# A change to a kernel

A Trainium2 kernel in raw Bass. Each change is traced through the code before it is run; then its result is given, and at the end why.

## The inputs

From the reference program:

~~~python
D_MODEL = 1024
BATCH = 1
SEQ = 512
DEPTH = 2
DEC_BATCH = 8
DEC_SEQ = 1
PAST_LEN = 1024
PAGE_SIZE = 128
HEAD_DIM = 64
A_HEADS = 4
A_KV_HEADS = 2
IDX_HEADS = 4
IDX_DIM = 64
TOPK_MAX = 256
B_HEADS = 4
C_HEADS = 4
D_HEADS = 4
D_GROUPS = 2
D_STATE = 128
D_CONV = 4
D_FF = 2816
FFN_CONV = 3
N_BRANCH = 4
ROPE_THETA = 10000.0
Q_BLOCK = 128
CHUNK = 128
EPS = 1e-6
NEG = -1e30
A_Q = A_HEADS * HEAD_DIM
A_KV = A_KV_HEADS * HEAD_DIM
A_IQ = IDX_HEADS * IDX_DIM
B_W = B_HEADS * HEAD_DIM
C_W = C_HEADS * HEAD_DIM
D_W = D_HEADS * HEAD_DIM
D_BC = D_GROUPS * D_STATE
D_CONV_CH = D_W + 2 * D_BC
IN_SPLITS = (A_Q, A_KV, A_KV, A_IQ, IDX_DIM, IDX_HEADS, B_W, B_W, B_W, C_W, C_W, C_W, C_HEADS, C_HEADS, C_W, D_W, D_CONV_CH, D_HEADS, N_BRANCH * D_MODEL)
IN_W = sum(IN_SPLITS)
kernel_name = 'hybrid_dsa_stickbreak_mlstm_ssd_convffn_step'
f32 = jnp.float32
~~~

The reference program's inputs, by name, type and shape:

~~~text
x_prompt: float32 [1, 512, 1024]
x_sample: float32 [8, 1, 1024]
cache_a_k: float32 [2, 80, 128, 2, 64]
cache_a_v: float32 [2, 80, 128, 2, 64]
cache_a_kidx: float32 [2, 80, 128, 64]
cache_b_k: float32 [2, 80, 128, 4, 64]
cache_b_v: float32 [2, 80, 128, 4, 64]
state_c_C: float32 [2, 8, 4, 64, 64]
state_c_n: float32 [2, 8, 4, 64]
state_c_m: float32 [2, 8, 4]
state_d_conv: float32 [2, 8, 3, 768]
state_d_ssm: float32 [2, 8, 4, 64, 128]
state_ffn_conv: float32 [2, 8, 2, 5632]
page_table: int32 [8, 8]
norm_mix_pre: float32 [2, 1024]
norm_mix_post: float32 [2, 1024]
w_in: float32 [2, 1024, 7760]
c_b_i: float32 [2, 4]
c_b_f: float32 [2, 4]
c_norm: float32 [2, 256]
d_conv_w: float32 [2, 4, 768]
d_conv_b: float32 [2, 768]
d_dt_bias: float32 [2, 4]
d_A_log: float32 [2, 4]
d_D: float32 [2, 4]
d_norm: float32 [2, 256]
w_br_a: float32 [2, 256, 1024]
w_br_b: float32 [2, 256, 1024]
w_br_c: float32 [2, 256, 1024]
w_br_d: float32 [2, 256, 1024]
w_out: float32 [2, 1024, 1024]
norm_ffn_pre: float32 [2, 1024]
norm_ffn_post: float32 [2, 1024]
ffn_up: float32 [2, 1024, 5632]
ffn_conv_w: float32 [2, 3, 5632]
ffn_conv_b: float32 [2, 5632]
ffn_down: float32 [2, 2816, 1024]
~~~

## The kernel

This version passes the check below. Parts that the changes do not touch are left out, as marked.

~~~python
import concourse.bass as bass
from concourse import mybir
from contextlib import ExitStack
L = 2
NPR = 512
NSM = 8
TOK = NPR + NSM
HALF = TOK // 2
DM = 1024
KD = DM // 128
DFF = 2816
JF = DFF // 128
NT = NPR // 128
PAGES = 8
PAST = 1024
POOL = 80
HD = 64
TOPK_P = 128
TOPK_S = 256
RING = 4
SLOT = 8 * 128
NEG = -1e30
TAKEN = -3e38
EPS = 1e-6
AQ, AK, AV, IQ, SM, BQ, BK, BV, CQ, CK, CV, CO, DZ, XX, XB, XC = (
    0, 2, 3, 4, 6, 7, 9, 11, 13, 15, 17, 19, 21, 23, 25, 27)
NPROJ = 29
IKD = 29
NF = 31
MERGED = 23
T_SM, T_AV, T_BV, T_CK, T_CV, T_XX, T_XB = -1, 0, 1, 3, 5, 7, 9
TO_TM = [(SM, T_SM), (AV, T_AV), (BV, T_BV), (BV + 1, T_BV + 1), (CK, T_CK), (CK + 1, T_CK + 1),
         (CV, T_CV), (CV + 1, T_CV + 1), (XX, T_XX), (XX + 1, T_XX + 1), (XB, T_XB), (XB + 1, T_XB + 1)]
V_NPRE, V_NPOST, V_FPRE, V_FPOST, V_CN, V_DN, V_DCW, V_DCB = 0, 8, 16, 24, 32, 34, 36, 60
V_FCW, V_FCB, V_D, V_BI, V_BFD, V_AL, V_SBI, V_SBF, V_SBD, V_SAL = 66, 198, 242, 244, 248, 256, 260, 262, 264, 266
NV = 268
S_N, S_M, S_DC, S_FC = 0, 16, 32, 176
NST = 880
C_ID, C_ONE, C_TRI, C_NTRI, C_NONE, C_PERM, C_DUP1, C_DUP2, C_BLK = (128 * i for i in range(9))
C_SEL = 1152
C_SELP = C_SEL + 512
C_SELS = C_SEL
C_AIW = C_SELP + 256
C_EM = C_AIW + 32
C_EB = C_EM + 8
C_SGN = C_EB + 32
C_EPS = C_SGN + 8
C_COS = C_EPS + 1
C_SIN = C_COS + TOK
NC_ = C_SIN + TOK
OFF = [0, 512, 896, 1152]
TRI_W = 1280
K_REC, V_REC = 512, 384
UPS = PAGES // 2
NU = NSM * UPS
class Signal:
    def __init__(self, sem, per):
        self.sem, self.per, self.n = sem, per, 0
    def nth(self, l, k):
        return self.sem, l * self.per + k + 1
    def all(self, l):
        return self.sem, (l + 1) * self.per
def trunk_kernel(nc, x_in, pages, consts, vecs, states, c_state, d_state, k_c, v_c,
                 w_proj, w_gate, w_br, w_out, w_up, w_down,
                 y_out, ka_o, va_o, ki_o, kb_o, vb_o, pc_o, pn_o, pm_o, dconv_o, dconv_s_o, pssm_o,
                 fconv_o, fconv_s_o, sc_o, sn_o, sm_o, sssm_o):
    f32 = mybir.dt.float32
    ALU = mybir.AluOpType
    ACT = mybir.ActivationFunctionType
    AX = mybir.AxisListType.X
    ctx = ExitStack()
    with ctx:
        def sb(name, shape, dt=f32):
            return ctx.enter_context(nc.sbuf_tensor(name, shape, dt))
        signals = []
        def sig(name, per):
            s = Signal(ctx.enter_context(nc.semaphore(name)), per)
            signals.append((name, s))
            return s
        X = sb("X", [128, KD, TOK])
        XN = sb("XN", [128, KD, TOK])
        F = sb("F", [128, NF, TOK])
        TM = sb("TM", [128, 11, NT, 128])
        R = sb("R", [128, RING, SLOT])
        S = sb("S", [128, 5, TOK])
        B1 = sb("B1", [128, TRI_W])
        B2 = sb("B2", [128, TRI_W])
        B3 = sb("B3", [128, TRI_W])
        K = sb("K", [128, NC_])
        V = sb("V", [128, L, NV])
        ST = sb("ST", [128, NST])
        CS = sb("CS", [128, 2, NSM, HD])
        HS = sb("HS", [128, 2, NSM, 128])
        PT = sb("PT", [1, NSM * PAGES], mybir.dt.int32)
        DO = sb("DO", [128, 6, 11])
        FO = sb("FO", [128, 2 * JF, 10])
        RT = sb("RT", [128, NT, 96])
        SMT = sb("SMT", [128, NT, 64])
        NEGA = sb("NEGA", [128, 8])
        SROW = sb("SROW", [128, 512])
        MR = sb("MR", [4, 512])
        ML = sb("ML", [4, 1])
        U4 = sb("U4", [128, NT])
        VU = sb("VU", [128, NT, HD])
        PST = sb("PST", [128, 386])
        M8 = sb("M8", [128, 8])
        MX = sb("MX", [128, 16])
        QI = sb("QI", [64, NSM, 32])
        QA = sb("QA", [128, NSM, 32])
        QB = sb("QB", [128, 2, NSM, 32])
        IWW = sb("IWW", [32, 8])
        DG = sb("DG", [32, 32])
        STM = S[0:8, 2:4, 0:512].rearrange("p a (c d) -> p a c d", d=128)
        SS = sb("SS", [128, 24, 16])
        OS = sb("OS", [128, 32])
        PS = ctx.enter_context(nc.psum_tensor("PS", [128, 8, 512], f32))
        def kc(col, n=128, p0=0, p1=128):
            return K[p0:p1, col:col + n]
        def pair(b):
            return PS[:, b:b + 2, 0:HALF]
        def halves(ap):
            return ap.rearrange("p (a t) -> p a t", a=2)
        ident = kc(C_ID)
        eps = K[:, C_EPS:C_EPS + 1]
        one = K[:, C_ONE:C_ONE + 1]
        loaded = sig("inputs_loaded", 0)
        pt_loaded = sig("page_table_loaded", 0)
        st_loaded = sig("states_loaded", 3 * 16)
        slot_full = [sig(f"slot{i}_full", 0) for i in range(RING)]
        tile_used = sig("tile_used", NPROJ + 2 * NU + 40 + 8 + 44 + 22)
        sq_ready = sig("squares_ready", 32)
        sq_added = sig("squares_added", 32)
        sum_ready = sig("sum_of_squares_ready", 4)
        root_ready = sig("root_ready", 4)
        norm_out = sig("norm_applied", 32)
        proj_out = sig("projection_copied", NPROJ)
        scaled = sig("queries_keys_scaled", 2)
        perm_done = sig("rotated_halves_ready", 7)
# ... lines 139 to 238 left out
        gl_done = sig("gelu_done", JF)
        h_ready = sig("hidden_ready", JF)
        dn_done = sig("down_chunk_done", 8)
        stored = sig("outputs_stored", 0)
        N_STORES = {0: 0}
        act_own = sig("act_own", 0)
        dve_own = sig("dve_own", 0)
        pool_own = sig("pool_own", 0)
        tiles_per = tile_used.per
        FIRST = {"proj": 0, "K": NPROJ, "V": NPROJ + NU, "gate": NPROJ + 2 * NU, "out": NPROJ + 2 * NU + 40,
                 "up": NPROJ + 2 * NU + 48, "down": NPROJ + 2 * NU + 92}
        full_at, at = [], [0] * RING
        for l in range(L):
            for n in range(tiles_per):
                cache = FIRST["K"] <= n < FIRST["gate"]
                at[(l * tiles_per + n) % RING] += 32 if cache else 16
                full_at.append(at[(l * tiles_per + n) % RING])
        def slot(l, n):
            return R[:, (l * tiles_per + n) % RING, :]
        def tile_done(l, n):
            return tile_used.nth(l, n)
        def full(l, n):
            m = l * tiles_per + n
            return slot_full[m % RING].sem, full_at[m]
        block = ctx.enter_context(nc.Block())
        @block.sync
        def _(sp):
            sp.dma_start(PT[:, :], pages).then_inc(pt_loaded.sem, 16)
            for dst, src in ((X[:, :, :], x_in), (K[:, :], consts), (V[:, :, :], vecs)):
                sp.dma_start(dst, src).then_inc(loaded.sem, 16)
            sp.wait_ge(pt_loaded.sem, 16)
            def room(l, n):
                m = l * tiles_per + n
                if m >= RING:
                    sp.wait_ge(tile_used.sem, m - RING + 1)
            def tile(l, n, src, width):
                room(l, n)
                sp.dma_start(slot(l, n)[:, 0:width], src).then_inc(full(l, n)[0], 16)
            for l in range(L):
                if l:
                    sp.wait_ge(stored.sem, N_STORES_UPTO[l - 1])
                sp.dma_start(ST[:, :], states[l]).then_inc(st_loaded.sem, 16)
                sp.dma_start(CS[:, :, :, :], c_state[l]).then_inc(st_loaded.sem, 16)
                sp.dma_start(HS[:, :, :, :], d_state[l]).then_inc(st_loaded.sem, 16)
                for c in range(NPROJ):
                    tile(l, c, w_proj[l, c], 1024)
                for what, rec, src in (("K", K_REC, k_c), ("V", V_REC, v_c)):
                    for u in range(NU):
                        n = FIRST[what] + u
                        room(l, n)
                        for j in range(2):
                            pg = sp.value_load(PT[0:1, 2 * u + j:2 * u + j + 1], min_val=0, max_val=POOL - 1)
                            sp.dma_start(slot(l, n)[:, rec * j:rec * (j + 1)],
                                         src[l, bass.ds(pg, 1)].rearrange("o p c -> (o p) c"))\
                              .then_inc(full(l, n)[0], 16)
                for d in range(KD):
                    for br in range(4):
                        tile(l, FIRST["gate"] + 5 * d + br, w_gate[l, 4 * d + br], 1024)
                    tile(l, FIRST["gate"] + 5 * d + 4, w_br[l, d], 1024)
                for d in range(KD):
                    tile(l, FIRST["out"] + d, w_out[l, d], 1024)
                for j in range(2 * JF):
                    tile(l, FIRST["up"] + j, w_up[l, j], 1024)
                for j in range(JF):
                    tile(l, FIRST["down"] + j, w_down[l, j], SLOT)
            sp.wait_ge(norm_out.sem, L * norm_out.per)
            sp.dma_start(y_out, X[:, :, :]).then_inc(stored.sem, 16)
            sp.wait_ge(stored.sem, N_STORES_UPTO[L])
        @block.tensor
        def _(pe):
            pe.wait_ge(loaded.sem, 48)
            mm = nc.tensor.matmul
            def dense(l, n, bank, rhs, blocks, first, last):
                pe.wait_ge(*full(l, n))
                w = slot(l, n)
                for k, r in enumerate(blocks):
                    for a in range(2):
                        i = mm(PS[:, bank + a, 0:HALF], w[:, k * 128:(k + 1) * 128],
                               rhs(r)[:, a * HALF:(a + 1) * HALF],
                               start=first and k == 0, stop=last and k == len(blocks) - 1)
                return i
            def used(l, n):
                pass
            def norm_sum(l, j):
                pe.wait_ge(*sq_added.nth(l, 8 * j + 7))
                for a in range(2):
                    i = mm(PS[:, 4 + a, 0:HALF], kc(C_ONE), S[:, 2, a * HALF:(a + 1) * HALF], start=True, stop=True)
                i.then_inc(sum_ready.sem, 1)
            def finish(i, s):
                i.then_inc(s.sem, 1)
            for l in range(L):
                norm_sum(l, 0)
                for c in range(NPROJ):
                    pe.wait_ge(*norm_out.nth(l, 7))
                    if c >= 2:
                        pe.wait_ge(*proj_out.nth(l, c - 2))
                    dense(l, c, 2 * (c % 2), lambda r: XN[:, r, :], range(KD), True, True).then_inc(tile_used.sem, 1)
                for i, c in enumerate([AQ, AQ + 1, AK, IQ, IQ + 1, SM, SM]):
                    pe.wait_ge(*proj_out.nth(l, c))
                    if i >= 2:
                        pe.wait_ge(*perm_used.nth(l, i - 2))
                    if i < 2:
                        pe.wait_ge(*root_ready.nth(l, 0))
                    for a in range(2):
                        if i < 5:
                            ins = mm(PS[:, 4 + 2 * (i % 2) + a, 0:HALF], kc(C_PERM),
                                     F[:, c, a * HALF:(a + 1) * HALF], start=True, stop=True)
                        else:
                            ins = mm(PS[:, 4 + 2 * (i % 2) + a, 0:HALF], kc((C_DUP1, C_DUP2)[i - 5], 128, 0, 64),
                                     F[0:64, c, a * HALF:(a + 1) * HALF], start=True, stop=True)
                    finish(ins, perm_done)
                pe.wait_ge(*rope_done.nth(l, 5))
# ... lines 351 to 362 left out
                CIN = SMT[:, :, 16:24]
# ... lines 364 to 478 left out
                    def logits(i, start):
                        return mm(PS[:, 4 + i, 0:NPR - 128 * i], F[r0:r0 + 64, BK + c, 128 * i:128 * i + 128],
                                  F[r0:r0 + 64, BQ + c, 128 * i:NPR], start=start, stop=True)
# ... lines 482 to 530 left out
                for u in range(NU):
                    b, t = divmod(u, UPS)
                    n = FIRST["K"] + u
                    pe.wait_ge(*full(l, n))
                    rec = slot(l, n).rearrange("p (j k c) -> p k j c", j=2, k=4)
                    bank, col = t // 2, 256 * (t % 2)
# ... lines 537 to 547 left out
                    for c in range(2):
                        ins = mm(PS[0:32, 2 + bank, col:col + 256], QB[:, c, b, :], rec[:, 1 + c],
                                 start=st and c == 0, stop=end and c == 1, skip_group_check=True)
                    ins.then_inc(tile_used.sem, 1)
                finish(mm(PS[0:32, 7, 0:8], K[64:68, C_AIW:C_AIW + 32], F[64:68, SM, NPR:TOK],
                          start=True, stop=True), sx_done)
# ... lines 554 to 580 left out
                for u in range(NU):
                    b, t = divmod(u, UPS)
                    n = FIRST["V"] + u
                    pe.wait_ge(*full(l, n))
                    for jj in range(2):
                        j, v0 = 2 * t + jj, V_REC * jj
                        mm(PS[:, 6, 4 * b:4 * b + 4], slot(l, n)[:, v0:v0 + 128],
                           S[:, 2, 32 * j + 4 * b:32 * j + 4 * b + 4], start=j == 0, stop=j == 7)
                        for c in range(2):
                            ins = mm(PS[:, 2 + c, 2 * b:2 * b + 2],
                                     slot(l, n)[:, v0 + 128 + 128 * c:v0 + 256 + 128 * c],
                                     S[:, 3, 32 * j + 4 * b + 2 * c:32 * j + 4 * b + 2 * c + 2],
                                     start=j == 0, stop=j == 7)
                    ins.then_inc(tile_used.sem, 1)
                pe.wait_ge(*sa_out.nth(l, 0))
                for s in (c_out, d_out):
                    pe.wait_ge(*s.nth(l, 1))
                for d in range(KD):
                    nb = FIRST["gate"] + 5 * d + 4
                    for br, o in enumerate((AQ, BQ, CQ, DZ)):
                        q = 4 * d + br
                        if q >= 2:
                            pe.wait_ge(*g_sig.nth(l, q - 2))
                        dense(l, nb - 4 + br, 2 * (q % 2), lambda r: XN[:, r, :], range(KD), True, True)\
                            .then_inc(tile_used.sem, 1)
                    pe.wait_ge(*full(l, nb))
                    for br, o in enumerate((AQ, BQ, CQ, DZ)):
                        q = 4 * d + br
                        if q >= 2:
                            pe.wait_ge(*br_used.nth(l, q - 2))
                        for k in range(2):
                            for a in range(2):
                                ins = mm(PS[:, 4 + 2 * (q % 2) + a, 0:HALF],
                                         slot(l, nb)[:, 256 * br + 128 * k:256 * br + 128 * k + 128],
                                         F[:, o + k, a * HALF:(a + 1) * HALF], start=k == 0, stop=k == 1)
                        finish(ins, tile_used if br == 3 else br_done)
                pe.wait_ge(*br_used.nth(l, 31))
                for d in range(KD):
                    if d >= 2:
                        pe.wait_ge(*sq_ready.nth(l, 8 + d - 2))
                    else:
                        pe.wait_ge(*g_sig.nth(l, 30 + d))
                    dense(l, FIRST["out"] + d, 2 * (d % 2), lambda r: F[:, MERGED + r, :], range(KD), True, True)\
                        .then_inc(tile_used.sem, 1)
                norm_sum(l, 1)
                norm_sum(l, 2)
                pe.wait_ge(*norm_out.nth(l, 23))
                for j in range(2 * JF):
                    if j >= 4:
                        pe.wait_ge(*up_evac.nth(l, j - 4))
                    dense(l, FIRST["up"] + j, 2 * (j % 4), lambda r: XN[:, r, :], range(KD), True, True)\
                        .then_inc(tile_used.sem, 1)
                for d in range(KD):
                    if d >= 2:
                        pe.wait_ge(*sq_ready.nth(l, 24 + d - 2))
                    else:
                        pe.wait_ge(*up_evac.nth(l, 2 * JF - 1))
                        pe.wait_ge(*h_ready.nth(l, JF - 1))
                    for k in range(JF):
                        t, e = divmod(JF * d + k, 8)
                        n = FIRST["down"] + t
                        if e == 0 or k == 0:
                            pe.wait_ge(*full(l, n))
                        for a in range(2):
                            ins = mm(PS[:, 2 * (d % 2) + a, 0:HALF], slot(l, n)[:, 128 * e:128 * e + 128],
                                     F[:, k, a * HALF:(a + 1) * HALF], start=k == 0, stop=k == JF - 1)
                        if k == JF - 1:
                            ins.then_inc(dn_done.sem, 1)
                            if e == 7:
                                pe.wait_ge(*dn_done.nth(l, d))
                                pe.sem_inc(tile_used.sem, 1)
                        elif e == 7:
                            ins.then_inc(tile_used.sem, 1)
                norm_sum(l, 3)
        @block.scalar
        def _(act):
            A = nc.scalar.activation
            def do(ins, s=act_own):
                ins.then_inc(s.sem, 1)
                s.n += 1
                act.wait_ge(s.sem, s.n)
            stores = [0]
            def store(dst, src):
                act.dma_start(dst, src).then_inc(stored.sem, 16)
            act.wait_ge(loaded.sem, 48)
            def squares(l, j, src):
                for k in range(KD):
                    m = 8 * j + k
                    if k >= 2:
                        act.wait_ge(*sq_added.nth(l, m - 2))
                    do(A(S[:, k % 2, :], src(k), ACT.Square), sq_ready)
            def root(l, j):
                act.wait_ge(*sum_ready.nth(l, j))
                do(A(halves(S[:, 3, :]), pair(4), ACT.Sqrt, bias=eps, scale=1.0 / DM), root_ready)
            for l in range(L):
                squares(l, 0, lambda k: X[:, k, :]) if l == 0 else None
                if l:
                    for k in range(KD):
                        act.wait_ge(*norm_out.nth(l - 1, 31))
                        if k >= 2:
                            act.wait_ge(*sq_added.nth(l, k - 2))
                        do(A(S[:, k % 2, :], X[:, k, :], ACT.Square), sq_ready)
                root(l, 0)
                for c in range(NPROJ):
                    act.wait_ge(*tile_done(l, c))
                    do(A(halves(F[:, c, :]), pair(2 * (c % 2)), ACT.Copy), proj_out)
                if l:
                    act.wait_ge(stored.sem, N_STORES_UPTO[l - 1])
                for c in range(7):
                    if c < 6:
                        if c >= 2:
                            pass
                        else:
                            act.wait_ge(*rope_done.nth(l, 5))
# ... lines 695 to 697 left out
                    if c >= 1:
                        act.wait_ge(*cv_done.nth(l, c - 1))
                        do(A(DO[:, c - 1, :], F[:, XX + c - 1, NPR - 3:TOK], ACT.Copy), cv_saved)
                        do(A(F[:, XX + c - 1, :], S[:, (c - 1) % 2, :], ACT.Silu), xbc_ready)
                for i, (src, dst) in enumerate(TO_TM):
# ... lines 703 to 806 left out
                def wide(ap):
                    return ap.rearrange("p (a c) -> p a c", a=2)
                act.wait_ge(*sx_done.nth(l, 0))
                do(A(wide(B3[0:32, 0:1024]), PS[0:32, 4:6, :], ACT.Relu))
                do(A(B3[0:32, 1024:1025], PS[0:32, 6, 0:1], ACT.Relu), sx_relu)
                do(A(wide(B1[0:32, 0:1024]), PS[0:32, 2:4, :], ACT.Copy), sb_zc)
                act.wait_ge(*sx_done.nth(l, 1))
                do(A(wide(B2[0:8, 0:1024]), PS[0:8, 4:6, :], ACT.Copy))
                do(A(B2[0:8, 1024:1025], PS[0:8, 7, 0:1], ACT.Copy), sx_score)
                act.wait_ge(*sb_zt.nth(l, 0))
                do(A(S[:, 1, 0:256], PS[:, 2, 0:256], ACT.Copy))
                do(A(S[:, 0, 0:256], S[:, 1, 0:256], ACT.Abs))
                do(A(S[:, 0, 0:256], S[:, 0, 0:256], ACT.Exp, scale=-1.0))
# ... lines 820 to 822 left out
                act.wait_ge(*sx_bc.nth(l, 0))
                act.wait_ge(*sa_max.nth(l, 0))
                do(A(B1[0:32, 0:1025], B1[0:32, 0:1025], ACT.Exp, bias=MX[0:32, 8:9], scale=0.125,
                     accum_out=MX[0:32, 9:10]), sa_exp)
                act.wait_ge(*sa_tr.nth(l, 0))
                do(A(S[:, 2, 0:256], PS[:, 4, 0:256], ACT.Copy), sa_trc)
                for q in range(32):
                    act.wait_ge(*tile_done(l, FIRST["gate"] + 5 * (q // 4) + q % 4))
                    if q >= 4:
                        act.wait_ge(*br_used.nth(l, q - 4))
                    do(A(halves(S[:, q % 4, :]), pair(2 * (q % 2)), ACT.Sigmoid), g_sig)
                def evac(l, j, done):
                    for d in range(KD):
                        act.wait_ge(*done(d))
                        do(A(halves(XN[:, d, :]), pair(2 * (d % 2)), ACT.Copy))
                        if d >= 2:
                            act.wait_ge(*sq_added.nth(l, 8 * j + d - 2))
                        else:
                            act.wait_ge(*(br_used.nth(l, 31) if j == 1 else h_ready.nth(l, JF - 1)))
                        do(A(halves(S[:, d % 2, :]), pair(2 * (d % 2)), ACT.Square), sq_ready)
                    root(l, j)
                evac(l, 1, lambda d: tile_done(l, FIRST["out"] + d))
                for k in range(KD):
                    act.wait_ge(*norm_out.nth(l, 8 + k))
                    if k >= 2:
                        act.wait_ge(*sq_added.nth(l, 16 + k - 2))
                    do(A(S[:, k % 2, :], X[:, k, :], ACT.Square), sq_ready)
                root(l, 2)
                for j in range(JF):
                    for g in range(2):
                        m = 2 * j + g
                        ch = g * JF + j
                        act.wait_ge(*tile_done(l, FIRST["up"] + m))
                        if m >= 2:
                            act.wait_ge(*fcv.nth(l, m - 2))
                        else:
                            act.wait_ge(*norm_out.nth(l, 23))
                        do(A(halves(S[:, g, :]), pair(2 * (m % 4)), ACT.Copy))
                        do(A(FO[:, ch, :], S[:, g, NPR - 2:TOK], ACT.Copy))
                        if j:
                            act.wait_ge(*h_ready.nth(l, j - 1))
                        do(A(halves(S[:, 2 + g, :]), pair(2 * (m % 4)), ACT.Identity,
                             bias=V[:, l, V_FCB + ch:V_FCB + ch + 1],
                             scale=V[:, l, V_FCW + 3 * ch + 2:V_FCW + 3 * ch + 3]), up_evac)
                    act.wait_ge(*fcv.nth(l, 2 * j + 1))
                    do(A(S[:, 4, :], S[:, 3, :], ACT.Gelu_apprx_tanh), gl_done)
                store(fconv_o[l], FO[:, :, :])
                store(fconv_s_o[l], ST[:, S_FC:S_FC + 4 * JF * 8])
                evac(l, 3, lambda d: dn_done.nth(l, d))
        @block.vector
        def _(dve):
            v_ = nc.vector
            def do(ins, s=dve_own):
                ins.then_inc(s.sem, 1)
                s.n += 1
                dve.wait_ge(s.sem, s.n)
            def tt(out, a, b, op, s=dve_own):
                do(v_.tensor_tensor(out, a, b, op), s)
            def stt(out, a, sc, b, o0, o1, s=dve_own):
                do(v_.scalar_tensor_tensor(out, a, sc, b, o0, o1), s)
            def ts(out, a, s1, s2, o0, o1, s=dve_own):
                do(v_.tensor_scalar(out, a, s1, s2, o0, o1), s)
# ... lines 885 to 887 left out
            def add_squares(l, j):
                for k in range(KD):
                    dve.wait_ge(*sq_ready.nth(l, 8 * j + k))
                    if k == 0:
                        do(v_.tensor_copy(S[:, 2, :], S[:, 0, :]), sq_added)
                    else:
                        tt(S[:, 2, :], S[:, 2, :], S[:, k % 2, :], ALU.add, sq_added)
                dve.wait_ge(*root_ready.nth(l, j))
                do(v_.reciprocal(S[:, 3, :], S[:, 3, :]))
            def pre_norm(l, j, col):
                add_squares(l, j)
                for k in range(KD):
                    stt(XN[:, k, :], X[:, k, :], V[:, l, col + k:col + k + 1], S[:, 3, :], ALU.mult, ALU.mult,
                        norm_out)
            def post_norm(l, j, col):
                add_squares(l, j)
                for k in range(KD):
                    stt(S[:, 4, :], XN[:, k, :], V[:, l, col + k:col + k + 1], S[:, 3, :], ALU.mult, ALU.mult)
                    tt(X[:, k, :], X[:, k, :], S[:, 4, :], ALU.add, norm_out)
            for l in range(L):
                def vc(col, n=1, p0=0, p1=128):
                    return V[p0:p1, l, col:col + n]
                pre_norm(l, 0, V_NPRE)
                for i, c in enumerate([AQ, AQ + 1, AK, IQ, IQ + 1]):
                    dve.wait_ge(*proj_out.nth(l, c))
                    tt(S[:, 0, :], F[:, c, :], kc(C_COS, TOK), ALU.mult)
                    dve.wait_ge(*perm_done.nth(l, i))
                    tt(halves(S[:, 1, :]), pair(4 + 2 * (i % 2)), halves(kc(C_SIN, TOK)), ALU.mult, perm_used)
                    tt(F[:, c, :], S[:, 0, :], S[:, 1, :], ALU.add, rope_done)
                dve.wait_ge(*perm_done.nth(l, 5))
                tt(halves(S[:, 0, :]), pair(6), halves(kc(C_COS, TOK)), ALU.mult, perm_used)
                dve.wait_ge(*perm_done.nth(l, 6))
                tt(halves(S[:, 1, :]), pair(4), halves(kc(C_SIN, TOK)), ALU.mult, perm_used)
                tt(F[:, IKD, :], S[:, 0, :], S[:, 1, :], ALU.add, rope_done)
                dve.wait_ge(st_loaded.sem, 48 * (l + 1))
                for c in range(6):
                    dve.wait_ge(*cv_init.nth(l, c))
                    y, x = S[:, c % 2, :], F[:, XX + c, :]
                    for k in range(3):
                        w = vc(V_DCW + 4 * c + k)
                        d = 3 - k
                        stt(y[:, d:NPR], x[:, 0:NPR - d], w, y[:, d:NPR], ALU.mult, ALU.add)
                        o = S_DC + 24 * c + 8 * k
                        stt(y[:, NPR:TOK], ST[:, o:o + 8], w, y[:, NPR:TOK], ALU.mult, ALU.add,
                            cv_done if k == 2 else dve_own)
                dve.wait_ge(*scaled.nth(l, 1))
                def place(t, h):
                    return t.rearrange("p b c -> p (b c)")[:, h:h + 36 * 7 + 1:36]
# ... lines 936 to 944 left out
                def bc3(ap, n, axis_len):
                    return ap.unsqueeze(1).to_broadcast([128, n, axis_len])
# ... lines 947 to 968 left out
                def fs(c0):
                    return F[:, c0:c0 + 2, NPR:TOK]
                def ss(i):
                    return SS[:, i, :].rearrange("p (c b) -> p c b", c=2)
                def bb(col):
                    return vc(col, 2).unsqueeze(2).to_broadcast([128, 2, NSM])
                dve.wait_ge(*xbc_ready.nth(l, 5))
# ... lines 976 to 1016 left out
                    def over(i):
                        return SS[:, i, 8 * c:8 * c + 8].unsqueeze(2).to_broadcast([128, NSM, wide])
# ... lines 1019 to 1125 left out
                def wide(ap):
                    return ap.rearrange("p (a c) -> p a c", a=2)
# ... lines 1128 to 1130 left out
                tt(wide(B1[0:32, 0:1024]), PS[0:32, 0:2, :], wide(B3[0:32, 0:1024]), ALU.add)
                tt(B1[0:32, 1024:1025], PS[0:32, 6, 1:2], B3[0:32, 1024:1025], ALU.add)
                do(v_.reduce_max(MX[0:32, 8:9], B1[0:32, 0:1025], AX))
                ts(MX[0:32, 8:9], MX[0:32, 8:9], -0.125, None, ALU.mult, ALU.bypass, sa_max)
# ... lines 1135 to 1139 left out
                tt(OS[:, :].rearrange("p (b h) -> p b h", h=4), PS[:, 7, 0:32].rearrange("p (b h) -> p b h", h=4),
                   F[:, AV, NPR:TOK].unsqueeze(2).to_broadcast([128, NSM, 4]), ALU.mult)
                dve.wait_ge(*tile_done(l, FIRST["V"] + NU - 1))
                tt(OS[:, :], OS[:, :], PS[:, 6, 0:32], ALU.add)
                for h in range(4):
                    r0 = 64 * (h // 2)
                    do(v_.tensor_copy(F[r0:r0 + 64, AQ + h % 2, NPR:TOK], OS[r0:r0 + 64, h:32:4]))
                for h in range(4):
                    r0, c = 64 * (h % 2), h // 2
                    do(v_.tensor_copy(F[r0:r0 + 64, BQ + c, NPR:TOK], PS[r0:r0 + 64, 2 + c, h % 2:16:2]),
                       sa_out if h == 3 else dve_own)
                dve.wait_ge(stored.sem, N_STORES_MID[l])
                for d in range(KD):
                    for br in range(4):
                        q = 4 * d + br
                        dve.wait_ge(*g_sig.nth(l, q))
                        dve.wait_ge(*(tile_done(l, FIRST["gate"] + 5 * d + 4) if br == 3
                                      else br_done.nth(l, 3 * d + br)))
                        p = pair(4 + 2 * (q % 2))
                        if br == 0:
                            tt(halves(F[:, MERGED + d, :]), halves(S[:, q % 4, :]), p, ALU.mult, br_used)
                        else:
                            tt(halves(S[:, 4, :]), halves(S[:, q % 4, :]), p, ALU.mult)
                            tt(F[:, MERGED + d, :], F[:, MERGED + d, :], S[:, 4, :], ALU.add, br_used)
                post_norm(l, 1, V_NPOST)
                pre_norm(l, 2, V_FPRE)
                for j in range(JF):
                    for g in range(2):
                        m, ch = 2 * j + g, g * JF + j
                        dve.wait_ge(*up_evac.nth(l, m))
                        u, y = S[:, g, :], S[:, 2 + g, :]
                        for k in range(2):
                            w = vc(V_FCW + 3 * ch + k)
                            d = 2 - k
                            stt(y[:, d:NPR], u[:, 0:NPR - d], w, y[:, d:NPR], ALU.mult, ALU.add)
                            o = S_FC + 16 * ch + 8 * k
                            stt(y[:, NPR:TOK], ST[:, o:o + 8], w, y[:, NPR:TOK], ALU.mult, ALU.add,
                                fcv if k == 1 else dve_own)
                    dve.wait_ge(*gl_done.nth(l, j))
                    tt(F[:, j, :], S[:, 2, :], S[:, 4, :], ALU.mult, h_ready)
                post_norm(l, 3, V_FPOST)
        @block.gpsimd
        def _(pool):
            g_ = nc.gpsimd
            def do(ins, s=pool_own):
                ins.then_inc(s.sem, 1)
                s.n += 1
                pool.wait_ge(s.sem, s.n)
            def diagonal(buf, i, base):
                return g_.affine_select(out=buf[:, OFF[i]:OFF[i] + 128], in_=buf[:, OFF[i]:OFF[i] + 128],
                                        pattern=[[1, 128]], compare_op=ALU.is_ge, fill=0.0, base=base,
                                        channel_multiplier=-1)
            pool.wait_ge(loaded.sem, 48)
            for l in range(L):
                pool.wait_ge(*proj_out.nth(l, CK + 1))
                do(g_.tensor_scalar(F[:, BQ:BQ + 2, :], F[:, BQ:BQ + 2, :], 0.125, None, ALU.mult), scaled)
                do(g_.tensor_scalar(F[:, CK:CK + 2, :], F[:, CK:CK + 2, :], 0.125, None, ALU.mult), scaled)
                pool.wait_ge(*r_trc.nth(l, 0))
                for s in range(8):
                    if s >= 2:
                        pool.wait_ge(*r_bc.nth(l, s - 2))
                    md = (B1, B2)[s % 2]
                    id8 = K[0:8, C_ID:C_ID + 8]
                    if s < 4:
                        out = md[0:8, 0:1024].rearrange("p (h b d) -> p h b d", h=2, b=NSM)
                        for hh in range(2):
                            do(g_.tensor_tensor(out[:, hh], STM[:, s // 4, s % 4, 64 * hh:64 * hh + 64].unsqueeze(1)
                                                .to_broadcast([8, NSM, HD]),
                                                id8.unsqueeze(2).to_broadcast([8, NSM, HD]), ALU.mult),
                               r_md if hh else pool_own)
                    else:
                        out = md[0:8, 0:1024].rearrange("p (b d) -> p b d", b=NSM)
                        do(g_.tensor_tensor(out, STM[:, s // 4, s % 4, :].unsqueeze(1).to_broadcast([8, NSM, 128]),
                                            id8.unsqueeze(2).to_broadcast([8, NSM, 128]), ALU.mult), r_md)
                for v in range(8):
                    pool.wait_ge(*ex_done.nth(l, v))
                    for i in range(NT):
                        do(diagonal(B1, i, 0), ex_mask if i == NT - 1 else pool_own)
                for h in range(4):
                    pool.wait_ge(*sp_done.nth(l, h))
                    for i in range(NT):
                        do(diagonal(B2, i, -1), sp_mask if i == NT - 1 else pool_own)
                    pool.wait_ge(*a_exp.nth(l, h))
                    for i in range(NT):
                        do(diagonal(B3, i, -1), a_mask if i == NT - 1 else pool_own)
                for i in range(NT):
                    pool.wait_ge(*ix_sum.nth(l, i))
                    blk = B1[:, 128 * i:128 * i + 128]
                    do(g_.affine_select(out=blk, in_=blk, pattern=[[-1, 128]], compare_op=ALU.is_ge, fill=NEG,
                                        base=0, channel_multiplier=1), ix_mask)
N_MID, N_END, N_ALL = 15, 17, 17
N_STORES_MID = [16 * (N_ALL * l + N_MID) for l in range(L)]
N_STORES_UPTO = [16 * N_ALL * (l + 1) for l in range(L)] + [16 * (N_ALL * L + 1)]
def _f(a, *order):
    return a
def kernel(**inputs):
# ... lines 1236 to 1256 left out
    def tiles(m, kk, nn):
        return m.reshape(L, kk, 128, nn, 128).transpose(0, 3, 2, 1, 4).reshape(L, nn, 128, kk * 128)
# ... lines 1259 to 1265 left out
    up = tiles(g["ffn_up"], KD, 2 * JF).reshape(L, 2, JF, 128, 1024).transpose(0, 2, 1, 3, 4)
# ... lines 1267 to 1269 left out
    def fm(v, n):
        return v.reshape(L, n, 128).transpose(0, 2, 1)
    def bcast(v):
        return np.broadcast_to(v[:, None, :], (L, 128, v.shape[1]))
    def heads(v):
        return np.repeat(v.reshape(L, 2, 2), 64, 2).transpose(0, 2, 1)
# ... lines 1276 to 1331 left out
    def dram(name):
        arr[name] = np.ascontiguousarray(arr[name])
        return nc.dram_tensor(name, arr[name].shape, dt_of(arr[name].dtype), kind="ExternalInput").ap()
# ... lines 1335 to 1339 left out
    outs = {n: nc.dram_tensor(n, s, mybir.dt.float32, kind="ExternalOutput").ap() for n, s in shapes.items()}
# ... lines 1341 to 1346 left out
    def rows(t, c):
        return t.reshape(L, -1, c, TOK).transpose(0, 3, 2, 1).reshape(L, TOK, -1)
# ... lines 1349 to 1376 left out
~~~

## The check

Each version is built for the chip and then run in the instruction-level simulator with its race detector on. The run must end, and the outputs must be finite and agree with the reference within bounds. A version can fail by a data race, a semaphore race, a deadlock, NaN or inf, wrong values, a read of memory that it has not written, or a refusal by the build. The simulator fills memory that was never written with NaN and refuses most reads of bytes that still belong to an earlier tile. The race detector takes semaphore waits and drains, with what follows from them, as order. Queue order serves between TensorE's matmuls and transposes, except in the row-tile case below; on another engine it does not order a compute instruction's write after an earlier compute instruction's read, whatever the distance. It also counts as data races, when nothing orders them, two engines on one PSUM bank and 32-partition quadrant, reads included; two matmuls from different row tiles of one tiling mode into one bank and quadrant; and two Pool instructions in which different Q7 cores both read or both write the same 16 partitions, the cores being counted from each operand's start partition. A wait on an engine's compute instruction covers its earlier compute instructions. Most reads of SBUF or PSUM bytes last written under another tensor's name are refused, padding included.

## Change 1, to the kernel above

~~~diff
--- before.py
+++ after.py
@@ -65,6 +65,7 @@
                  y_out, ka_o, va_o, ki_o, kb_o, vb_o, pc_o, pn_o, pm_o, dconv_o, dconv_s_o, pssm_o,
                  fconv_o, fconv_s_o, sc_o, sn_o, sm_o, sssm_o):
     f32 = mybir.dt.float32
+    f32r = mybir.dt.float32r
     ALU = mybir.AluOpType
     ACT = mybir.ActivationFunctionType
     AX = mybir.AxisListType.X
@@ -78,14 +79,20 @@
             signals.append((name, s))
             return s
         X = sb("X", [128, KD, TOK])
-        XN = sb("XN", [128, KD, TOK])
+        XH = sb("XH", [128, KD, TOK], f32r)
+        RB = sb("RB", [128, TOK])
         F = sb("F", [128, NF, TOK])
-        TM = sb("TM", [128, 11, NT, 128])
+        with nc.sbuf_tensor("TM", [128, 11, NT, 128], f32) as TM:
+            pass
+        WH = sb("WH", [128, 2, SLOT], f32r)
+        WL = sb("WL", [128, 2, SLOT], f32r)
+        sb("TM_rest", [128, 11 * NT * 128 - 4 * SLOT])
         R = sb("R", [128, RING, SLOT])
         S = sb("S", [128, 5, TOK])
-        B1 = sb("B1", [128, TRI_W])
-        B2 = sb("B2", [128, TRI_W])
-        B3 = sb("B3", [128, TRI_W])
+        with nc.sbuf_tensor("B1", [128, TRI_W], f32) as B1, nc.sbuf_tensor("B2", [128, TRI_W], f32) as B2, \
+                nc.sbuf_tensor("B3", [128, TRI_W], f32) as B3, nc.sbuf_tensor("VU", [128, NT, HD], f32) as VU:
+            pass
+        XL = sb("XL", [128, KD, TOK], f32r)
         K = sb("K", [128, NC_])
         V = sb("V", [128, L, NV])
         ST = sb("ST", [128, NST])
@@ -101,7 +108,6 @@
         MR = sb("MR", [4, 512])
         ML = sb("ML", [4, 1])
         U4 = sb("U4", [128, NT])
-        VU = sb("VU", [128, NT, HD])
         PST = sb("PST", [128, 386])
         M8 = sb("M8", [128, 8])
         MX = sb("MX", [128, 16])
@@ -128,6 +134,11 @@
         st_loaded = sig("states_loaded", 3 * 16)
         slot_full = [sig(f"slot{i}_full", 0) for i in range(RING)]
         tile_used = sig("tile_used", NPROJ + 2 * NU + 40 + 8 + 44 + 22)
+        xt_ready = sig("normalised_ready", 16)
+        xh_ready = sig("leading_part_ready", 16)
+        xl_again = sig("rest_part_ready_again", 8)
+        w_hi = sig("weight_leading_part_ready", 105)
+        w_lo = sig("weight_rest_part_ready", 105)
         sq_ready = sig("squares_ready", 32)
         sq_added = sig("squares_added", 32)
         sum_ready = sig("sum_of_squares_ready", 4)
@@ -257,6 +268,11 @@
             return R[:, (l * tiles_per + n) % RING, :]
         def tile_done(l, n):
             return tile_used.nth(l, n)
+        def split_no(n):
+            return (n if n < FIRST["K"] else n - FIRST["up"] + 61 if n >= FIRST["up"]
+                    else NPROJ + (n - FIRST["gate"]) // 5 * 4 + (n - FIRST["gate"]) % 5)
+        SPLIT = (list(range(NPROJ)) + [FIRST["gate"] + 5 * (q // 4) + q % 4 for q in range(32)]
+                 + [FIRST["up"] + j for j in range(2 * JF)])
         def full(l, n):
             m = l * tiles_per + n
             return slot_full[m % RING].sem, full_at[m]
@@ -317,8 +333,17 @@
                                rhs(r)[:, a * HALF:(a + 1) * HALF],
                                start=first and k == 0, stop=last and k == len(blocks) - 1)
                 return i
-            def used(l, n):
-                pass
+            def dense_split(l, n, bank):
+                m = split_no(n)
+                pe.wait_ge(*w_hi.nth(l, m))
+                pe.wait_ge(*w_lo.nth(l, m))
+                for k in range(KD):
+                    for w, x in ((WH, XH), (WH, XL), (WL, XH)):
+                        for a in range(2):
+                            i = mm(PS[:, bank + a, 0:HALF], w[:, m % 2, k * 128:(k + 1) * 128],
+                                   x[:, k, a * HALF:(a + 1) * HALF], start=k == 0 and w is WH and x is XH,
+                                   stop=k == KD - 1 and w is WL)
+                i.then_inc(tile_used.sem, 1)
             def norm_sum(l, j):
                 pe.wait_ge(*sq_added.nth(l, 8 * j + 7))
                 for a in range(2):
@@ -332,7 +357,7 @@
                     pe.wait_ge(*norm_out.nth(l, 7))
                     if c >= 2:
                         pe.wait_ge(*proj_out.nth(l, c - 2))
-                    dense(l, c, 2 * (c % 2), lambda r: XN[:, r, :], range(KD), True, True).then_inc(tile_used.sem, 1)
+                    dense_split(l, c, 2 * (c % 2))
                 for i, c in enumerate([AQ, AQ + 1, AK, IQ, IQ + 1, SM, SM]):
                     pe.wait_ge(*proj_out.nth(l, c))
                     if i >= 2:
@@ -595,14 +620,14 @@
                 pe.wait_ge(*sa_out.nth(l, 0))
                 for s in (c_out, d_out):
                     pe.wait_ge(*s.nth(l, 1))
+                pe.wait_ge(*xl_again.nth(l, 7))
                 for d in range(KD):
                     nb = FIRST["gate"] + 5 * d + 4
                     for br, o in enumerate((AQ, BQ, CQ, DZ)):
                         q = 4 * d + br
                         if q >= 2:
                             pe.wait_ge(*g_sig.nth(l, q - 2))
-                        dense(l, nb - 4 + br, 2 * (q % 2), lambda r: XN[:, r, :], range(KD), True, True)\
-                            .then_inc(tile_used.sem, 1)
+                        dense_split(l, nb - 4 + br, 2 * (q % 2))
                     pe.wait_ge(*full(l, nb))
                     for br, o in enumerate((AQ, BQ, CQ, DZ)):
                         q = 4 * d + br
@@ -628,8 +653,7 @@
                 for j in range(2 * JF):
                     if j >= 4:
                         pe.wait_ge(*up_evac.nth(l, j - 4))
-                    dense(l, FIRST["up"] + j, 2 * (j % 4), lambda r: XN[:, r, :], range(KD), True, True)\
-                        .then_inc(tile_used.sem, 1)
+                    dense_split(l, FIRST["up"] + j, 2 * (j % 4))
                 for d in range(KD):
                     if d >= 2:
                         pe.wait_ge(*sq_ready.nth(l, 24 + d - 2))
@@ -669,6 +693,18 @@
                     if k >= 2:
                         act.wait_ge(*sq_added.nth(l, m - 2))
                     do(A(S[:, k % 2, :], src(k), ACT.Square), sq_ready)
+            def split(l, m):
+                if m < 105:
+                    act.wait_ge(*full(l, SPLIT[m]))
+                    if m >= 2:
+                        act.wait_ge(*tile_done(l, SPLIT[m - 2]))
+                    elif l:
+                        act.wait_ge(*tile_done(l - 1, SPLIT[103 + m]))
+                    do(A(WH[:, m % 2, :], slot(l, SPLIT[m]), ACT.Copy), w_hi)
+            def leading(l, half):
+                for k in range(KD):
+                    act.wait_ge(*xt_ready.nth(l, 8 * half + k))
+                    do(A(XH[:, k, :], S[:, k % 2, :], ACT.Copy), xh_ready)
             def root(l, j):
                 act.wait_ge(*sum_ready.nth(l, j))
                 do(A(halves(S[:, 3, :]), pair(4), ACT.Sqrt, bias=eps, scale=1.0 / DM), root_ready)
@@ -680,8 +716,12 @@
                         if k >= 2:
                             act.wait_ge(*sq_added.nth(l, k - 2))
                         do(A(S[:, k % 2, :], X[:, k, :], ACT.Square), sq_ready)
+                split(l, 0)
                 root(l, 0)
+                leading(l, 0)
                 for c in range(NPROJ):
+                    if c + 1 < NPROJ:
+                        split(l, c + 1)
                     act.wait_ge(*tile_done(l, c))
                     do(A(halves(F[:, c, :]), pair(2 * (c % 2)), ACT.Copy), proj_out)
                 if l:
@@ -826,32 +866,39 @@
                      accum_out=MX[0:32, 9:10]), sa_exp)
                 act.wait_ge(*sa_tr.nth(l, 0))
                 do(A(S[:, 2, 0:256], PS[:, 4, 0:256], ACT.Copy), sa_trc)
+                split(l, NPROJ)
                 for q in range(32):
+                    if q + 1 < 32:
+                        split(l, NPROJ + q + 1)
                     act.wait_ge(*tile_done(l, FIRST["gate"] + 5 * (q // 4) + q % 4))
                     if q >= 4:
                         act.wait_ge(*br_used.nth(l, q - 4))
                     do(A(halves(S[:, q % 4, :]), pair(2 * (q % 2)), ACT.Sigmoid), g_sig)
-                def evac(l, j, done):
+                def evac(l, j, done, out):
                     for d in range(KD):
                         act.wait_ge(*done(d))
-                        do(A(halves(XN[:, d, :]), pair(2 * (d % 2)), ACT.Copy))
+                        do(A(halves(F[:, out + d, :]), pair(2 * (d % 2)), ACT.Copy))
                         if d >= 2:
                             act.wait_ge(*sq_added.nth(l, 8 * j + d - 2))
                         else:
                             act.wait_ge(*(br_used.nth(l, 31) if j == 1 else h_ready.nth(l, JF - 1)))
                         do(A(halves(S[:, d % 2, :]), pair(2 * (d % 2)), ACT.Square), sq_ready)
                     root(l, j)
-                evac(l, 1, lambda d: tile_done(l, FIRST["out"] + d))
+                evac(l, 1, lambda d: tile_done(l, FIRST["out"] + d), 0)
                 for k in range(KD):
                     act.wait_ge(*norm_out.nth(l, 8 + k))
                     if k >= 2:
                         act.wait_ge(*sq_added.nth(l, 16 + k - 2))
                     do(A(S[:, k % 2, :], X[:, k, :], ACT.Square), sq_ready)
+                split(l, 61)
                 root(l, 2)
+                leading(l, 1)
                 for j in range(JF):
                     for g in range(2):
                         m = 2 * j + g
                         ch = g * JF + j
+                        if m + 1 < 2 * JF:
+                            split(l, 61 + m + 1)
                         act.wait_ge(*tile_done(l, FIRST["up"] + m))
                         if m >= 2:
                             act.wait_ge(*fcv.nth(l, m - 2))
@@ -868,7 +915,7 @@
                     do(A(S[:, 4, :], S[:, 3, :], ACT.Gelu_apprx_tanh), gl_done)
                 store(fconv_o[l], FO[:, :, :])
                 store(fconv_s_o[l], ST[:, S_FC:S_FC + 4 * JF * 8])
-                evac(l, 3, lambda d: dn_done.nth(l, d))
+                evac(l, 3, lambda d: dn_done.nth(l, d), JF)
         @block.vector
         def _(dve):
             v_ = nc.vector
@@ -894,20 +941,34 @@
                         tt(S[:, 2, :], S[:, 2, :], S[:, k % 2, :], ALU.add, sq_added)
                 dve.wait_ge(*root_ready.nth(l, j))
                 do(v_.reciprocal(S[:, 3, :], S[:, 3, :]))
+            def split(l, m):
+                if m < 105:
+                    dve.wait_ge(*w_hi.nth(l, m))
+                    tt(WL[:, m % 2, :], slot(l, SPLIT[m]), WH[:, m % 2, :].bitcast(f32), ALU.subtract, w_lo)
             def pre_norm(l, j, col):
                 add_squares(l, j)
+                do(v_.tensor_copy(RB[:, :], S[:, 3, :]))
+                def rest(k):
+                    dve.wait_ge(*xh_ready.nth(l, 4 * j + k))
+                    tt(XL[:, k, :], S[:, k % 2, :], XH[:, k, :].bitcast(f32), ALU.subtract, norm_out)
                 for k in range(KD):
-                    stt(XN[:, k, :], X[:, k, :], V[:, l, col + k:col + k + 1], S[:, 3, :], ALU.mult, ALU.mult,
-                        norm_out)
-            def post_norm(l, j, col):
+                    if k >= 2:
+                        rest(k - 2)
+                    stt(S[:, k % 2, :], X[:, k, :], V[:, l, col + k:col + k + 1], RB[:, :], ALU.mult, ALU.mult,
+                        xt_ready)
+                rest(6)
+                rest(7)
+            def post_norm(l, j, col, out):
                 add_squares(l, j)
                 for k in range(KD):
-                    stt(S[:, 4, :], XN[:, k, :], V[:, l, col + k:col + k + 1], S[:, 3, :], ALU.mult, ALU.mult)
+                    stt(S[:, 4, :], F[:, out + k, :], V[:, l, col + k:col + k + 1], S[:, 3, :], ALU.mult, ALU.mult)
                     tt(X[:, k, :], X[:, k, :], S[:, 4, :], ALU.add, norm_out)
             for l in range(L):
                 def vc(col, n=1, p0=0, p1=128):
                     return V[p0:p1, l, col:col + n]
                 pre_norm(l, 0, V_NPRE)
+                for m in range(NPROJ):
+                    split(l, m)
                 for i, c in enumerate([AQ, AQ + 1, AK, IQ, IQ + 1]):
                     dve.wait_ge(*proj_out.nth(l, c))
                     tt(S[:, 0, :], F[:, c, :], kc(C_COS, TOK), ALU.mult)
@@ -1148,10 +1209,19 @@
                     r0, c = 64 * (h % 2), h // 2
                     do(v_.tensor_copy(F[r0:r0 + 64, BQ + c, NPR:TOK], PS[r0:r0 + 64, 2 + c, h % 2:16:2]),
                        sa_out if h == 3 else dve_own)
+                for k in range(KD):
+                    stt(S[:, k % 2, :], X[:, k, :], V[:, l, V_NPRE + k:V_NPRE + k + 1], RB[:, :], ALU.mult, ALU.mult)
+                    tt(XL[:, k, :], S[:, k % 2, :], XH[:, k, :].bitcast(f32), ALU.subtract, xl_again)
                 dve.wait_ge(stored.sem, N_STORES_MID[l])
+                split(l, NPROJ)
                 for d in range(KD):
                     for br in range(4):
                         q = 4 * d + br
+                        if br == 0:
+                            for i in range(1, 4):
+                                split(l, NPROJ + q + i)
+                        elif br == 2 and d + 1 < KD:
+                            split(l, NPROJ + q + 2)
                         dve.wait_ge(*g_sig.nth(l, q))
                         dve.wait_ge(*(tile_done(l, FIRST["gate"] + 5 * d + 4) if br == 3
                                       else br_done.nth(l, 3 * d + br)))
@@ -1161,11 +1231,14 @@
                         else:
                             tt(halves(S[:, 4, :]), halves(S[:, q % 4, :]), p, ALU.mult)
                             tt(F[:, MERGED + d, :], F[:, MERGED + d, :], S[:, 4, :], ALU.add, br_used)
-                post_norm(l, 1, V_NPOST)
+                post_norm(l, 1, V_NPOST, 0)
                 pre_norm(l, 2, V_FPRE)
+                split(l, 61)
                 for j in range(JF):
                     for g in range(2):
                         m, ch = 2 * j + g, g * JF + j
+                        if m + 1 < 2 * JF:
+                            split(l, 61 + m + 1)
                         dve.wait_ge(*up_evac.nth(l, m))
                         u, y = S[:, g, :], S[:, 2 + g, :]
                         for k in range(2):
@@ -1177,7 +1250,7 @@
                                 fcv if k == 1 else dve_own)
                     dve.wait_ge(*gl_done.nth(l, j))
                     tt(F[:, j, :], S[:, 2, :], S[:, 4, :], ALU.mult, h_ready)
-                post_norm(l, 3, V_FPOST)
+                post_norm(l, 3, V_FPOST, JF)
         @block.gpsimd
         def _(pool):
             g_ = nc.gpsimd
~~~

### Trace

1. The diff, hunk by hunk.
 - Dtype: `f32r` is added.
 - Storage: `XN` becomes `XH` (f32r), and `RB` [128,520] is new. `TM` is entered and left, so `WH`, `WL` and `TM_rest` take its bytes. `B1`, `B2`, `B3` and `VU` are entered and left, so `XL` takes theirs.
 - Signals: `xt_ready` 16, `xh_ready` 16, `xl_again` 8, `w_hi` and `w_lo` 105 each.
 - Index helpers: `split_no` and `SPLIT`.
 - PE: `dense_split` replaces `dense` for projections, gates and up, and there is a wait on `xl_again`.
 - ACT: `split`, `leading`, and `evac` into F at offset 0 or JF.
 - DVE: `split`, `pre_norm` through `RB` and `S`, `post_norm` from F, and a rebuild of `XL` before the gates.

2. Overlay sizes. `TM` is 11*4*128 = 5632 words. `WH`+`WL` = 4096 and `TM_rest` = 5632-4*1024 = 1536, sum 5632. The B group is 3*1280+256 = 4096 words and `XL` is 8*520 = 4160, so it runs 64 words past the group, before `K` is allocated. No live tensor is covered beyond the intended ones.

3. Space, in words.
 - X 4160, XH 4160, RB 520, F 16120, TM area 5632, R 4096, S 2600, XL 4160: 41448.
 - K is 3041 (C_COS = 2001, plus 1040), V 536, ST 880, CS 1024, HS 2048, PT 64: 49041.
 - DO 66, FO 440, RT 384, SMT 256, NEGA 8, SROW 512, MR 512, ML 1, U4 4, PST 386: 51610.
 - M8 8, MX 16, QI 256, QA 256, QB 512, IWW 8, DG 32, SS 384, OS 32: 53114.
 That is 212456 bytes. The Trainium skill's SBUF page leaves about 208 KiB after the descriptor scratch. The margin is about 400 bytes; rounding each tensor to 32 bytes adds about 120 (K, DO, ML, U4, PST). It fits, provided the left-out lines 139 to 238 allocate nothing large.

4. Split numbering. `SPLIT` holds 29 + 32 + 44 = 105 tiles. `split_no(gate+5)` = 29+4+0 = 33 = SPLIT index of q=4. `split_no(up)` = 61. Gate splits on DVE: 29 first; at d=0, br 0 gives 30, 31, 32; br 2 (q=2) gives 29+4 = 33; d=1 gives 34, 35, 36. At d=7 the last is 29+28+3 = 60. Up: 61, then 62 to 104. Each engine issues all 105 in order, matching both counts per layer.

5. Does a buffer get overwritten while read? ACT writes `WH[:, m % 2, :]` after `tile_done(l, SPLIT[m - 2])`; PE reached that only after `w_hi` and `w_lo` of m-2, so DVE's read of WH is covered too. DVE writes WL after `w_hi.nth(l, m)`, inheriting the same wait. At the layer seam parity slips: m=0 uses half 0, last used by m=104, yet the wait names SPLIT[103]. ACT however passed `dn_done.nth(l, d)` in `evac(l, 3, ...)` before, and down matmuls follow every up matmul on PE; a wait on an engine's compute instruction covers its earlier compute instructions. The slip does no harm.

6. Ring slots now have readers on ACT and DVE. SP refills on `tile_used`, which PE raises only after both splits of that tile; the reads are finished. DVE has no wait on `full`, but `w_hi` follows ACT's `act.wait_ge(*full(l, SPLIT[m]))`.

7. `dense_split` flags: start is true at k=0 for (WH, XH) once in each of two banks, stop at k=7 with WL. Groups use different banks (a=0,1), so neither start clears the other. Both operands are f32r, 128 stationary and 260 moving columns, fp32 into PSUM. The three products leave only the lo*lo term out. Whether the copy rounds exactly as the matmul expects is not stated by the Trainium skill; with WH as written, WL is the exact remainder against those stored bytes.

8. `pre_norm`: k=0 and 1 write S rows 0 and 1; ACT copies to `XH`; at k=2, `rest(0)` waits `xh_ready`, reads S row 0, then row 0 is rewritten. At k=7 row 1 is rewritten after `rest(5)`. `rest(6)`, `rest(7)` finish, giving 8 `norm_out`. Index `4 * j + k` is 0..7 for j=0 and 8..15 for j=2, matching `8 * half + k`. PE's waits on norm_out 7 and 23 hold for XL directly and XH through DVE.

9. Rebuild of `XL`. The B buffers hold other data in between. DVE reaches the rebuild after `tile_done(l, FIRST["V"] + NU - 1)`, so PE's reads of B1 and the ACT steps PE waited on are over; Pool's last B1 masks come earlier still, their consumers being in left-out lines. `X` is unchanged since pre_norm 0, `RB` is rewritten only by pre_norm 2, and `XH` is untouched, so the same values result. ACT's first sigmoid into S row 0 waits for a gate tile, which PE starts after `xl_again.nth(l, 7)`. No race on S.

10. TM bytes. ACT writes WH at `split(l, NPROJ)` after `sa_tr`, a PE step behind the prompt attention, and TM was written by ACT after `tile_done(l, 28)`. All eleven TM slots (0 to 10) are rewritten through `TO_TM` each layer. Could a store DMA still read TM there? The store lines are left out. The host helper `rows` reshapes outputs by TOK, which matches F rather than TM with its 512 tokens.

11. Could B or VU bytes be read before being rewritten under their name in layer 1? Printed writers (Pool's `md`, the `B1[0:32, 0:1024]` copies and column 1024) precede their reads each layer. Many of the others are left out.

12. Deadlock in projections: ACT at c does `split(c+1)`, needing tile c-1 done, then waits tile c. PE at c needs `w_lo` c, which DVE issues right after `pre_norm`, waiting on nothing later. At l=1, `split(1, 0)` needs a tile that SP loads after 17 stores; the last two are issued before `evac(l, 3, ...)`. It closes.

13. Deadlock in gates, at d=1: DVE br 0 waits `w_hi` for q=7, issued by ACT at iteration 6. That needs g_sig 5, hence br_used(1) (done in d=0) and tile q=5 (w_lo of q=5, already issued). The slot for q=7 is gate tile 8, needing tile 4, finished with d=0's branches. At br 2, split q=8 needs iteration 7, hence iteration 6's `br_used(2)` from d=0. Progress holds. The final d skips `q + 2`.

14. Up phase: DVE's `split(61+m+1)` precedes `up_evac(m)`, and ACT issues that `w_hi` before waiting tile m; at m=2j+2 ACT gets there after gelu j, which DVE released by `fcv`. No cycle.

15. `evac` into F. j=1 writes rows 0 to 7 after out-tile matmuls, which follow all branch reads; stores of those rows are covered because DVE waited `N_STORES_MID` before the first `br_used`. DVE reads them before `h_ready` overwrites. j=3 writes rows 22 to 29 while PE reads 0 to 21; the merged rows 23 to 30 are long consumed. The next layer's projection copies wait on `norm_out.nth(l - 1, 31)`.

16. Weighing. No printed line yields a fault. The riskiest new access is the `XL` rewrite over B1 to VU; it is closed by the wait on the last V tile before it and `xl_again.nth(l, 7)` after it. Residual risks are the margin of about 400 bytes, hidden reads of TM or B bytes, and f32r precision. The forecast is that the version passes.

Verdict before the run: it passes the check (chance of passing: 77 in 100).

### Result

The version passed the check.

## Why change 1 passed

A near version deadlocked:

~~~text
DeadlockException: Deadlock detected!
simulate(): machine quiescent with 44 timeline(s) still parked — deadlock:
  core 0 I-19723: parked on SemWait { wait: SyncWait { sync_type: semaphore, id: 107, ant_name: Some("tile_used"), wait_mode: sem_ge_imm, wait_value: Some(96), wait_reg: None }, receive_overhead_ns: 8 }
  core 0 I-1983: parked on SemWait { wait: SyncWait { sync_type: semaphore, id: 107, ant_name: Some("tile_used"), wait_mode: sem_ge_imm, wait_value: Some(96), wait_reg: None }, receive_overhead_ns: 0 }
[cut]
~~~

From that version to this one:

~~~diff
--- before.py
+++ after.py
@@ -1218,6 +1218,9 @@
                     for br in range(4):
                         q = 4 * d + br
-                        if q + 1 < 32:
-                            split(l, NPROJ + q + 1)
+                        if br == 0:
+                            for i in range(1, 4):
+                                split(l, NPROJ + q + i)
+                        elif br == 2 and d + 1 < KD:
+                            split(l, NPROJ + q + 2)
                         dve.wait_ge(*g_sig.nth(l, q))
                         dve.wait_ge(*(tile_done(l, FIRST["gate"] + 5 * d + 4) if br == 3
~~~

The place that could most easily break is the gate loop. PE issues all four `dense_split` calls of a `d` before the first branch matmul, and each waits on `w_lo`. DVE writes `WL`, but at `br == 0` it also waits on `br_done`, which PE raises only after those four gates. The line `for i in range(1, 4): split(l, NPROJ + q + i)` issues the three remaining splits before that wait. The line `elif br == 2 and d + 1 < KD` issues the next `d`'s first one.

The near version issued only `split(l, NPROJ + q + 1)` at each q. At q = 0 it made gate 1's rest part, then waited for `br_done` 0. PE finished gates 0 and 1, then waited at gate 2 for `w_lo` 31 of the split numbering, which DVE would issue only at q = 1. That is a cycle.

The message fits. Gate tiles begin at 29 + 64 = 93, so gate 2 is tile 95, and `tile_done` asks `tile_used` for 96. ACT waits for exactly that before its sigmoid at q = 2, and SP's `room` asks for 96 before it loads tile 99. Those are likely the two printed waits; the message names no engine. The rule comes from the code: engines run their own streams in order and block on waits.

The trace in hindsight. The forecast was right. Step 13 was the deciding one, though it worked d = 1 and never said that PE needs all four `w_lo` values before any `br_done`; d = 0 follows the same lines. Its values recount: q = 7 is gate tile 8, needing tile 4. Step 16 ranked the `XL` rewrite as riskiest, while the near version broke in the gate splits. Steps 3, 9, 10 and 11 rested partly on left-out lines. The result settles, for the checker, the margin of about 400 bytes, the hidden reads of the `TM` and B bytes, and the f32r precision. How the chip itself rounds to f32r stays open (not run).

To carry over. When work on a second engine is inserted ahead of a matmul, list every matmul that the PE queue issues before the signal this engine waits for next. Check that the preparation for all of them is issued before that wait.
